# A change to a kernel

A Trainium2 kernel in raw Bass. Each change is traced through the code before it is run; then its result is given, and at the end why.

## The inputs

From the reference program:

~~~python
D_MODEL = 1024
BATCH = 1
SEQ = 256
DEPTH = 2
HEAD_DIM = 64
H_GDN = (3 * D_MODEL) // (8 * HEAD_DIM)
H_MOBA = D_MODEL // (4 * HEAD_DIM)
H_MLSTM = D_MODEL // HEAD_DIM - H_GDN - H_MOBA
W_GDN = H_GDN * HEAD_DIM
W_MOBA = H_MOBA * HEAD_DIM
W_MLSTM = H_MLSTM * HEAD_DIM
MIX_WIDTH = W_GDN + W_MOBA + W_MLSTM
CONV_WIDTH = 4
GDN_CHUNK = 64
MLSTM_CHUNK = 64
MOBA_BLOCK = 256
MOBA_TOPK = 3
MOBA_Q_BLOCK = 128
D_FF = 2816
N_SUB = 3
ALPHA = (2 * DEPTH) ** 0.25
BETA_INIT = (8 * DEPTH) ** -0.25
ADA_INIT = 0.1
LN_EPS = 1e-5
NORM_EPS = 1e-6
IN_SIZES = [3 * W_GDN, H_GDN, H_GDN, W_GDN,
            3 * W_MOBA,
            2 * W_MLSTM, W_MLSTM, H_MLSTM, H_MLSTM, W_MLSTM]
IN_SPLITS = [int(s) for s in np.cumsum(IN_SIZES)[:-1]]
D_IN = int(sum(IN_SIZES))
N_MEM = 256
DA_HEADS = 4
DA_HEAD_DIM = 64
DA_V_DIM = 2 * DA_HEAD_DIM
DA_WIDTH = DA_HEADS * DA_V_DIM
HG_HEADS = 4
HG_DK = 128
HG_DV = 128
HG_WIDTH = HG_HEADS * HG_DV
HG_CHUNK = 64
HG_MIN_FORGET = 1e-20
def setup_inputs(seed=0):
    out = dict(first_inputs(seed))
    for name, value in second_inputs(seed + 1).items():
        if name != "x":
            out[name + "_2"] = value
    return out
def setup_inputs(seed=0):
    import zlib
    import numpy as np
    out = dict(_drawn_inputs(seed))
    spreads = {}
    factors = {'gdn_norm': 25.454,
     'mlstm_i_bias': 64.0,
     'mlstm_norm': 7.145,
     'da_lambda_2': 3.352,
     'da_norm_g_2': 21.668,
     'hg_lb_fwd_2': 8.0,
     'hg_lb_bwd_2': 23.265,
     'hg_norm_g_2': 29.475,
     'conv_b_2': 6.688,
     'mem_2': 2.938,
     'w_mem_kv_2': 2.975}
    for name, (base, spread) in spreads.items():
        noise = np.random.default_rng([zlib.crc32(name.encode()), seed]).standard_normal(out[name].shape)
        drawn = base * np.exp(spread * noise) if base else spread * noise
        out[name] = __import__('jax').numpy.asarray(drawn.astype(out[name].dtype))
    for name, factor in factors.items():
        out[name] = (out[name] * factor).astype(out[name].dtype)
    return out
~~~

## The kernel

This version passes the check below. Parts that the changes do not touch are left out, as marked.

~~~python
import math
from contextlib import ExitStack
import numpy as np
import concourse.bass as bass
from concourse import mybir
F32 = mybir.dt.float32
F32R = mybir.dt.float32r
I32 = mybir.dt.int32
ALU = mybir.AluOpType
ACT = mybir.ActivationFunctionType
AX = mybir.AxisListType.X
ADD, SUB, MUL, MAX, MIN = ALU.add, ALU.subtract, ALU.mult, ALU.max, ALU.min
D = 1024
T = 256
FF = 2816
NF = FF // 128
ALPHA = 4 ** 0.25
CH = 2048
# ... lines 19 to 24 stand in the diff
        ("ada_b", 144), ("ln_g", 48), ("ln_b", 48), ("lin_g", 8), ("lin_b", 8), ("ln1_g", 16), ("ln1_b", 16),
        ("ln2_g", 16), ("ln2_b", 16), ("gconv", 72), ("mconv", 48), ("cw", 264), ("cb", 88), ("lbf", 8), ("lbb", 8),
# ... lines 27 to 32 left out
def mixer1_cols():
# ... lines 34 to 38 left out
    tm = [r(1152, 1164) + r(3468, 3480)]
# ... lines 40 to 44 left out
    out += [("tm", c) for c in tm[1:]]
    return out
def mixer2_cols():
# ... lines 48 to 53 stand in the diff
    def ffn(l, i):
        a = []
        for m in range(NF // 2):
            a += [("w13", l, i, 0, m), ("w13", l, i, 1, m)]
        return a
    wkv = [("wkv", l, n) for l in range(2) for n in range(4)]
# ... lines 60 to 78 stand in the diff
    return s
def weave(body, extra):
    out, n = [], 0
    for i, b in enumerate(body):
        out.append(b)
        while n < len(extra) * (i + 1) // len(body):
            out.append(extra[n])
            n += 1
    return out
# ... lines 88 to 93 left out
    S = np.zeros((len(SCHED), 128, CH), np.float32)
# ... lines 95 to 150 left out
    rows = []
# ... lines 152 to 158 left out
    cols = np.concatenate(rows, 0).T
    heads = np.zeros((2, 128, 2), np.float32)
# ... lines 161 to 166 left out
    vec = np.concatenate([a.reshape(-1, D) for a in (
        inp["ada_b"].reshape(2, 3, 3, D)[:, :, 2], inp["ln_g"], inp["ln_b"], inp["ln_in_g_2"][None], inp["ln_in_b_2"][None],
        inp["ln1_g_2"], inp["ln1_b_2"], inp["ln2_g_2"], inp["ln2_b_2"])], 0)
# ... lines 170 to 183 left out
VEC = dict(gate=0, ln_g=6, ln_b=12, lin_g=18, lin_b=19, ln1_g=20, ln1_b=22, ln2_g=24, ln2_b=26)
# ... lines 185 to 193 left out
class Queues:
    def __init__(self, nc, ctx):
        self.nc, self.ctx = nc, ctx
        self.sem, self.cnt, self.seen, self.q = {}, {}, {}, {}
        for e in ("pe", "dve", "act", "pool", "sp"):
            self.sem[e] = ctx.enter_context(nc.semaphore("s_" + e))
# ... lines 200 to 202 left out
    def op(self, e, fn, after, inc=True):
# ... lines 204 to 212 left out
    def dma(self, e, sem, out, in_, *after):
        if sem not in self.sem:
            self.sem[sem] = self.ctx.enter_context(self.nc.semaphore("d_" + sem))
            self.cnt[sem] = 0
        self.op(e, lambda g: g.dma_start(out, in_), after, inc=False)
        w, fn, _ = self.q[e][-1]
        self.q[e][-1] = (w, fn, (sem, 16))
        self.cnt[sem] += 16
        return (sem, self.cnt[sem])
    def wait(self, e, *after):
        self.op(e, None, after, inc=False)
    def now(self, *engines):
        return [(e, self.cnt[e]) for e in (engines or ("pe", "dve", "act", "pool")) if self.cnt[e]]
    def play(self, e, eng):
        for w, fn, inc in self.q[e]:
# ... lines 228 to 235 left out
        self.t, self.lo, self.hi, self.dep = t, lo, hi, dep
# ... lines 237 to 241 left out
    def get(self, shape, dt=F32, high=False):
        size = (int(np.prod(shape[1:])) * 4 + 31) // 32 * 32
        fr = sorted(self.free_)
        runs, i = [], 0
        while i < len(fr):
            j = i
            while j + 1 < len(fr) and fr[j + 1][0] == fr[j][1]:
                j += 1
            if fr[j][1] - fr[i][0] >= size:
                runs.append((fr[i][0], fr[j][1]))
            i = j + 1
        assert runs, ("full", shape, [(a, b - a) for a, b, _ in fr])
        lo = runs[-1][1] - size if high else runs[0][0]
        hi = lo + size
        dep, rest = [], []
        for a, b, t in fr:
            if b <= lo or a >= hi:
                rest.append((a, b, t))
                continue
            dep += t
            if a < lo:
                rest.append((a, lo, t))
            if b > hi:
                rest.append((hi, b, t))
        self.free_ = rest
        self.n += 1
        return Buf(self.nc.alloc_sbuf_tensor_at(f"t{self.n}", list(shape), dt, offset=lo), lo, hi, dep)
    def fits(self, shape):
        size = (int(np.prod(shape[1:])) * 4 + 31) // 32 * 32
        end, run = None, 0
        for a, b, _ in sorted(self.free_):
# ... lines 273 to 277 left out
    def put(self, buf, *after):
        self.free_.append((buf.lo, buf.hi, flat(after, [])))
# ... lines 280 to 283 left out
class Prog:
    def __init__(self, nc, ctx, dram):
        self.Q = Queues(nc, ctx)
        self.nc, self.dram = nc, dram
        self.M = Mem(nc, (nc.sbuf_base + 31) // 32 * 32, nc.sbuf_usable_end // 32 * 32)
# ... lines 289 to 294 left out
    def tt(self, e, out, a, b, o, *after):
        return self.Q.op(e, lambda g: g.tensor_tensor(out, a, b, o), after)
    def ts(self, e, out, a, s1, s2, o1, o2, *after):
        if s2 is None:
            return self.Q.op(e, lambda g: g.tensor_scalar(out, a, s1, None, o1), after)
        return self.Q.op(e, lambda g: g.tensor_scalar(out, a, s1, s2, o1, o2), after)
    def stt(self, out, a, s, b, o1, o2, *after):
        return self.Q.op("dve", lambda g: g.scalar_tensor_tensor(out=out, in0=a, scalar=s, in1=b, op0=o1, op1=o2), after)
    def act(self, out, a, f, *after, **k):
        return self.Q.op("act", lambda g: g.activation(out, a, f, **k), after)
# ... lines 305 to 314 left out
    def mm(self, out, l, r, start, stop, *after, inc=False, share=False):
        self.held += 1 + (l.dtype == F32)
        return self.Q.op("pe", lambda g: g.matmul(out, l, r, start=start, stop=stop, skip_group_check=share), after, inc=inc)
    def tr(self, out, a, *after, inc=False):
        self.held += 1
        n = a.shape[0]
        return self.Q.op("pe", lambda g: g.transpose(out, a, self.ident[0:n, 0:n]), after, inc=inc)
    def bank(self):
        i = next(i % 8 for i in range(self.pn, self.pn + 8) if self.pfree[i % 8] is not None)
        self.pn = i + 1
        t = self.pfree[i]
        self.pfree[i] = None
        return i, self.ps[i], t
    def done(self, i, *after):
        assert self.pfree[i] is None
        self.pfree[i] = flat(after, [])
    def mark(self, name):
        self.marks.append((name, self.held))
    def tap(self, name, ap, *after):
        if name in self.dram:
            self.xt_ = [self.xt_, self.Q.dma("sp", "tap", self.dram[name], ap, after, self.Q.now())]
    def start(self, first=0, last=None):
        Q, M = self.Q, self.M
        self.C = M.get([128, NCONST])
        self.COL = M.get([128, NROW])
        self.HD = M.get([128, 4])
        self.CV = M.get([128, 8])
        self.SC = M.get([128, 8])
        self.POS = M.get([128, 2], I32)
        self.X = M.get([128, 2, D])
        self.G = [M.get([128, D]) for _ in range(1)]
        self.ones = M.get([128, 128])
        self.AB = M.get([128, 16])
        self.acc = M.get([128, D])
        self.accfree = self.acct = None
        self.mod = [M.get([128, 3, 8]) for _ in range(2)]
        self.W = [M.get([128, CH]) for _ in range(NW)]
        self.H = [M.get([128, CH], F32R) for _ in range(NH)]
        self.L = [M.get([128, CH], F32R) for _ in range(NH)]
# ... lines 354 to 364 stand in the diff
        self.wfree = [[] for _ in range(NW)]
        self.hfree = [[] for _ in range(NH)]
        self.landed, self.ready, self.where = {}, {}, {}
        self.nd = self.np_ = self.nt = self.nh = self.rel = 0
        self.tasks = []
        self.lows = []
        self.pending = []
        self.gate_t = [[], []]
        self.mod_t = [{}, {}]
        self.tsc = self.act(self.SC[:, :], self.CV[:, :], ACT.Silu, self.tcv)
        for _ in range(NW):
# ... lines 376 to 384 left out
    def prepare(self):
# ... lines 386 to 394 left out
        else:
# ... lines 396 to 400 left out
            def low():
                t2 = self.tt("dve", self.L[h][:, 0:sz], self.W[w][:, 0:sz], self.H[h][:, 0:sz], SUB, t1)
                self.wfree[w] = [t1, t2]
                self.ready[n] = [t1, t2]
                self.load()
            self.lows.append(low)
            return
        self.load()
    def low(self):
# ... lines 410 to 418 stand in the diff
            self.nt += 1
        n = self.nt
        assert self.S[n] == what, (self.S[n], what)
# ... lines 422 to 427 left out
    def ahead(self, n, k):
        want = n
        while k and want + 1 < len(self.S):
            want += 1
            if self.S[want][0] != "ada":
                k -= 1
        while self.np_ <= min(want, len(self.S) - 1):
            if self.S[self.np_][0] != "ada" and self.nh - self.rel >= NH:
                assert self.np_ > n
                break
            self.prepare()
# ... lines 439 to 441 left out
    def beside(self, n=1):
        idle = 0
        while n and self.tasks and idle < len(self.tasks):
            g = self.tasks.pop(0)
            had = list(self.M.free_)
            r = next(g, "end")
            if r == "end":
                idle = 0
                continue
            self.tasks.append(g)
            if r == "wait":
                idle = idle + 1 if had == self.M.free_ else 0
            else:
# ... lines 455 to 460 stand in the diff
    def room(self, shape, dt=F32, **k):
# ... lines 462 to 475 stand in the diff
        Wv = rr(W[:, :], "p (k n) -> p k n", k=2)
        t = None
# ... lines 478 to 485 stand in the diff
        self.acct = t
        self.wfree[n % NW] = [t]
# ... lines 488 to 490 left out
        def columns():
# ... lines 492 to 502 left out
        def spread():
            xs = []
            for i in range(2):
                b, P, f = self.bank()
                s = slice(i * 512, i * 512 + 512)
                u = self.mm(P[:, :], self.ones[:, :], A[:, s], True, True, t, f, self.tones, inc=True)
                x = self.tt("dve", self.G[0][:, s], P[:, :], self.G[0][:, s], ADD, u, self.tgb)
                self.done(b, x)
# ... lines 511 to 517 stand in the diff
    def up(self, h, H, L, rd, xh, xl, xt, n, cb):
        Hv = rr(H[:, 0:8 * n], "p (k n) -> p k n", k=8)
        Lv = rr(L[:, 0:8 * n], "p (k n) -> p k n", k=8)
        for m in range(n // 128):
            b, P, f = self.bank()
            w = [rd, f]
            for k in range(8):
                w = [w, xt[k]]
                o = slice(m * 128, m * 128 + 128)
                self.mm(P[:, 0:T], Hv[:, k, o], xh[:, k, :], k == 0, False, w)
                self.mm(P[:, 0:T], Hv[:, k, o], xl[:, k, :], False, False)
                t = self.mm(P[:, 0:T], Lv[:, k, o], xh[:, k, :], False, k == 7, inc=k == 7)
                w = []
# ... lines 531 to 539 stand in the diff
        Lv = rr(L[:, 0:8 * n], "p (k n) -> p k n", k=8)
        for a in range(2):
            b, P, f = self.bank()
            w = [rd, f]
            for k in range(8):
                w = [w, xt[k]]
                o = slice(a * 128, a * 128 + 128)
                self.mm(P[:, 0:n], xh[:, k, o], Hv[:, k, :], k == 0, False, w)
                self.mm(P[:, 0:n], xh[:, k, o], Lv[:, k, :], False, False)
                t = self.mm(P[:, 0:n], xl[:, k, o], Hv[:, k, :], False, k == 7, inc=k == 7)
                w = []
# ... lines 551 to 586 stand in the diff
            t.append(self.Q.op("dve", lambda g, i=i: g.bn_stats(st[:, a, 4 + 6 * i:10 + 6 * i], r[:, a, i * 512:i * 512 + 512]), after))
# ... lines 588 to 604 stand in the diff
        w = self.abfree
        if mod is None:
            t1 = self.cp("dve", A, g, self.tc2, w)
            t2 = self.cp("dve", B, b, self.tc2, w)
            return [t1, t2]
        p, l, j = mod
        m = self.mod[p]
        tm = [v for k, v in self.mod_t[p].items()]
        t1 = self.tt("dve", A, g, m[:, 1, :], MUL, tm, self.tc2, w)
        t2 = self.tt("dve", B, b, m[:, 1, :], MUL, tm, self.tc2, w)
# ... lines 615 to 683 stand in the diff
        hh = M.get([128, NF, T], F32R)
        hl = M.get([128, NF, T], F32R)
        sa = M.get([128, 4, T])
        hf = M.get([128, 2, T])
        ht = {}
        sfree = [sa.dep] * 4
        hfr = [hf.dep] * 2
        late = []
# ... lines 692 to 694 left out
        for m in range(NF // 2):
# ... lines 696 to 701 left out
            def on_b(k, P, t):
# ... lines 703 to 707 left out
                def split():
                    t2 = self.cp("act", hh[:, f, :], hf[:, u, :], t1, hh.dep)
                    t3 = self.tt("dve", hl[:, f, :], hf[:, u, :], hh[:, f, :], SUB, t2, hl.dep)
# ... lines 711 to 714 left out
            h, H, L, rd = self.take(("w13", l, i, 0, m))
            self.up(h, H, L, rd, self.XH, self.XL, xt, 256, on_a)
            h, H, L, rd = self.take(("w13", l, i, 1, m))
            t = self.up(h, H, L, rd, self.XH, self.XL, xt, 256, on_b)
        flush()
# ... lines 720 to 730 stand in the diff
        hl = M.get([128, NF, T], F32R)
        ya = M.get([128, 4, T])
        yb = M.get([128, 2, T])
        hf = M.get([128, 2, T])
        ht = {}
        afree, bfree, hfr = [ya.dep] * 4, [yb.dep] * 2, [hf.dep] * 2
        late = []
# ... lines 738 to 747 left out
        for m in range(NF // 2):
# ... lines 749 to 757 left out
            def on_b(k, P, t):
# ... lines 759 to 764 left out
                def split():
                    t3 = self.cp("act", hh[:, f, :], hf[:, u, :], t2, hh.dep)
# ... lines 767 to 771 left out
            h, H, L, rd = self.take(("wup", l, 0, m))
            self.up(h, H, L, rd, self.XH, self.XL, xt, 256, on_a)
            h, H, L, rd = self.take(("wup", l, 1, m))
            t = self.up(h, H, L, rd, self.XH, self.XL, xt, 256, on_b)
        flush()
# ... lines 777 to 787 stand in the diff
        self.gate_bias(l, 1)
        cols = mixer1_cols()
        gt = M.get([128, 2, 128])
# ... lines 791 to 798 left out
        t1 = self.mset("pool", vx[:, :, :, :], 1.0, vx.dep)
        tg = {}
# ... lines 801 to 825 left out
        tm, mix, rows = {}, [], []
        late = []
# ... lines 828 to 844 left out
        for n, (kind, c) in enumerate(cols):
# ... lines 846 to 852 left out
            else:
# ... lines 854 to 870 left out
                te = self.tokmajor(h, H, L, rd, self.XH, self.XL, xt, w, tmcb)
        M.put(self.XH, te)
        M.put(self.XL, te)
        self.mark("mix.tasks")
# ... lines 875 to 888 stand in the diff
        mk = lambda s: M.get(s)
        RT, RB, RC, DC = mk([128, 2, 2, 128]), mk([128, T]), mk([128, T]), mk([128, 4])
        self.PSEL = mk([128, 9, 128])
# ... lines 892 to 894 left out
        A, B, y, e, gl, G, Mx, ir, dd = (mk([128, T + 1]) for _ in range(9))
        for t in (RB, RC, DC, A, B, y, Mx, ir):
            z.append(self.mset("pool", t[:, :], 0.0, t.dep))
        b, P, f = self.bank()
# ... lines 899 to 939 left out
        o.append(self.act(B[q1, w], Mx[q1, 1:T + 1], ACT.Exp, tM, scale=-1.0))
        t = self.act(y[q2, w], G[q0, w], ACT.Exp, tG)
        o.append(self.tt("dve", B[q2, w], y[q2, w], A[q2, w], MUL, t, tb))
        g4 = G[q1, w][:, 63:T:64]
# ... lines 944 to 950 stand in the diff
                t = self.tr(P[:, (2 * i + a) * 128:(2 * i + a) * 128 + 128], S[:, a * 128:a * 128 + 128], o, f, inc=i + a == 2)
        trt = self.cp("act", rr(RT[:, :, :, :], "p i a c -> p (i a c)"), P[:, :], t, RT.dep)
        self.done(b, trt)
        for x in (A, B, y, e, gl, G, Mx, ir, dd):
# ... lines 955 to 1004 left out
        tmp = yield from self.room([128, T])
        tf = tmp.dep
# ... lines 1007 to 1019 left out
        Q, M = self.Q, self.M
# ... lines 1021 to 1023 left out
        tn = []
# ... lines 1025 to 1157 left out
        ts_ = self.mset("pool", S2[:, :, :], 0.0, S2.dep)
# ... lines 1159 to 1197 left out
        mh, ml = mix
        sq = yield from self.room([128, 2, 384])
        ms = yield from self.room([128, 4, 6])
        tf = []
# ... lines 1202 to 1213 left out
        Q, M = self.Q, self.M
        S = yield from self.room([128, 4, 384])
# ... lines 1216 to 1246 left out
        mh, ml = mix
# ... lines 1248 to 1261 left out
    def mlstm(self, l, cq, tq, vx, so, ready, rows, mix, tm):
        Q, M = self.Q, self.M
# ... lines 1264 to 1276 left out
        b, P, f = self.bank()
# ... lines 1278 to 1286 left out
        ks = yield from self.room([128, 2, 384])
# ... lines 1288 to 1295 left out
        ts_ = self.mset("pool", Cx[:, :, :], 0.0, Cx.dep)
        tn = []
# ... lines 1298 to 1326 left out
        tf = []
        while not mix:
            yield "wait"
        mh, ml = mix
        for a in range(2):
# ... lines 1332 to 1345 left out
            tf.append(self.tt("dve", h6(hc[:, a, :]), h6(hc[:, a, :]), bc(s[:, a, 6, :], 64), MUL, t))
            yield
# ... lines 1348 to 1354 stand in the diff
        qs = M.get([128, 4, T])
        K2 = M.get([128, 2, 4, T])
# ... lines 1357 to 1362 left out
        R = {}
# ... lines 1364 to 1391 left out
        tmx, mix = {}, []
# ... lines 1393 to 1409 left out
        for n in range(18):
            h, H, L, rd = self.take(("win2", l, n))
# ... lines 1412 to 1418 left out
        while not M.fits([128, 12, T]):
            assert self.beside(), M.free_
        mh = M.get([128, 12, T], F32R, high=True)
        while not M.fits([128, 12, T]):
# ... lines 1423 to 1440 stand in the diff
        M.put(mf, t1, t2)
        xt = [[t1, t2]] * 8
        self.mkv = []
        for l in range(2):
# ... lines 1445 to 1447 left out
            for n in range(4):
                h, H, L, rd = self.take(("wkv", l, n))
# ... lines 1450 to 1460 left out
            ts_ = [Q.dma("pool", f"kv{l}", self.dram["kv"][l, :, 1024 * i:1024 * i + 1024], rr(b[:, :, :], "p k t -> p (k t)"), o)
# ... lines 1462 to 1470 left out
        Q, M = self.Q, self.M
# ... lines 1472 to 1485 left out
    def hg_levels(self, l, lb, qs, K2, B2, tq, tf, R):
        Q, M = self.Q, self.M
        lo = 2.0 ** -63
        E = M.get([128, 2, 4, T])
# ... lines 1490 to 1511 left out
        A = M.get([128, 8, 128])
# ... lines 1513 to 1533 left out
        todo.append(lambda t=t: meet(KL[1], qs, self.ident, [t, tq], 1))
# ... lines 1535 to 1564 left out
        Q, M = self.Q, self.M
        A, ta, tk, tb, E = R["attn"]
# ... lines 1567 to 1596 left out
        for _ in range(6):
# ... lines 1598 to 1623 left out
        tf = []
        while not mix:
            yield "wait"
        mh, ml = mix
# ... lines 1628 to 1660 left out
    def rotary(self):
        Q, M = self.Q, self.M
        self.CS = M.get([128, 2, 2, 8])
        z = M.get([128, 2, 4, 8])
        p = M.get([128, 2])
        t = self.cp("dve", p[:, :], self.POS[:, :], self.tpos, p.dep)
        out = []
        c1 = 6.28125
        c2 = float(np.float32(np.round((2 * math.pi - c1) * 2 ** 20) / 2 ** 20))
        c3 = 2 * math.pi - c1 - c2
        big = 1.5 * 2 ** 23
        for a in range(2):
            x, k, r, y = (z[:, a, i, :] for i in range(4))
            t1 = self.ts("dve", x, self.freq, p[:, a:a + 1], None, MUL, None, t, self.tc, z.dep)
            t2 = self.ts("dve", k, x, 1 / (2 * math.pi), None, MUL, None, t1)
            t2 = self.ts("dve", k, k, big, None, ADD, None, t2)
            t2 = self.ts("dve", k, k, -big, None, ADD, None, t2)
            t2 = self.stt(r, k, -c1, x, MUL, ADD, t2)
            t2 = self.stt(r, k, -c2, r, MUL, ADD, t2)
            t2 = self.stt(r, k, -c3, r, MUL, ADD, t2)
            t2 = self.ts("dve", r, r, 3.1415925, -3.1415925, MIN, MAX, t2)
            out.append(self.act(self.CS[:, 1, a, :], r, ACT.Sin, t2, self.CS.dep))
            t3 = self.ts("dve", y, r, -1.0, None, MUL, None, t2)
            t3 = self.tt("dve", y, y, r, MAX, t3)
            t3 = self.ts("dve", y, y, -1.0, math.pi / 2, MUL, ADD, t3)
            out.append(self.act(self.CS[:, 0, a, :], y, ACT.Sin, t3, self.CS.dep))
        M.put(z, out)
        M.put(p, out)
        self.tcs = out
# ... lines 1690 to 1696 left out
        Q, M = self.Q, self.M
# ... lines 1698 to 1707 left out
        tm = yield from self.room([128, 2, 4, 16, 8])
# ... lines 1709 to 1773 left out
        tf = []
        while not mix:
            yield "wait"
        mh, ml = mix
# ... lines 1778 to 1790 left out
    def memory(self, l, xq, tx, mix, tmx):
        Q, M = self.Q, self.M
# ... lines 1793 to 1798 left out
        mh, ml = mix
# ... lines 1800 to 1833 left out
        back.pop(0)()
        for x in (pp, mx, pT, xq, mk, mv):
# ... lines 1836 to 1847 stand in the diff
        out = []
        for f in range(8):
# ... lines 1850 to 1853 left out
            t3 = self.tt("dve", self.XL[:, f, :], tmp[:, s, :], self.XH[:, f, :], SUB, t2, t1, self.XL.dep)
            tf[s] = t3
            out.append([t1, t3])
        self.mod_t[p] = {"free": out}
# ... lines 1858 to 1884 stand in the diff
        g, b = ROW[n + "_g"] + 8 * i, ROW[n + "_b"] + 8 * i
# ... lines 1886 to 1915 stand in the diff
        Q.wait("sp", t)
def build(nc, dram, keep=None):
    ctx = ExitStack()
    with ctx:
# ... lines 1920 to 1928 left out
        def _(e):
            p.Q.play("sp", e)
        @block.tensor
        def _(e):
            p.Q.play("pe", e)
        @block.vector
        def _(e):
# ... lines 1936 to 1942 left out
def kernel(**inputs):
# ... lines 1944 to 1950 left out
    dram = {k[3:]: nc.dram_tensor(k, v.shape, _mybir.dt.from_np(v.dtype), kind="ExternalInput").ap() for k, v in arrays.items()}
    out = nc.dram_tensor("out_0", (2, 128, D), F32, kind="ExternalOutput").ap()
    dram["out"] = out
    dram["kv"] = nc.dram_tensor("kv", (2, 128, 2048), F32, kind="Internal").ap()
# ... lines 1955 to 1957 left out
~~~

## The check

Each version is built for the chip and then run in the instruction-level simulator with its race detector on. The run must end, and the outputs must be finite and agree with the reference within bounds. A version can fail by a data race, a semaphore race, a deadlock, NaN or inf, wrong values, a read of memory that it has not written, or a refusal by the build. The simulator fills memory that was never written with NaN and refuses most reads of bytes that still belong to an earlier tile.

## Change 1, to the kernel above

~~~diff
--- before.py
+++ after.py
@@ -19,6 +19,8 @@
 NW = 4
 NH = 3
 NEG = -1e30
+GATE_PAUSE = 5
+STEPS = 1
 def row_index():
     at, n = {}, 0
     for name, rows in (
@@ -48,6 +50,8 @@
     r = lambda a, b: list(range(a, b))
     order = [1536, 2048, 2560, 3072, 3584, 0, 512, 1024, 4096]
     return [r(o + h, o + h + 256) for o in order for h in (0, 256)]
+ADA = {(0, 0): [(0, 1), (0, 2)], (0, 1): [], (0, 2): [(1, 0), (1, 1)], (1, 0): [(1, 2)], (1, 1): [], (1, 2): []}
+WOUT2 = [2, 3, 4, 5, 0, 1]
 def schedule():
     s = []
     ada = lambda l, j, v: [("ada", l, j, v, q) for q in range(4)]
@@ -60,19 +64,19 @@
     s += weave(ada(0, 0, 0) + ada(0, 0, 1), wkv)
     for l in range(2):
         for j in range(3):
-            nxt = (l, j + 1) if j < 2 else (l + 1, 0)
-            late = ada(*nxt, 0) + ada(*nxt, 1) if nxt[0] < 2 else []
-            gate = ada(l, j, 2)
+            extra = ada(l, j, 2)
+            for nl, nj in ADA[l, j]:
+                extra += ada(nl, nj, 0) + ada(nl, nj, 1)
             if j == 1:
                 body = [("win", l, n) for n in range(len(mixer1_cols()))]
-                tail = [("wout", l, k) for k in range(4)]
-                s += weave(body, gate + late) + tail
+                s += weave(body, extra) + [("wout", l, k) for k in range(4)]
             else:
-                s += weave(ffn(l, j // 2), gate + late)
-                s += [("w2", l, j // 2, k) for k in range(NF // 2)]
+                w2 = [("w2", l, j // 2, k) for k in range(NF // 2)]
+                n = len(extra) * 2 // 3
+                s += weave(ffn(l, j // 2), extra[:n]) + weave(w2[:8], extra[n:]) + w2[8:]
     for l in range(2):
         s += [("win2", l, n) for n in range(18)]
-        s += [("wout2", l, k) for k in range(6)]
+        s += [("wout2", l, k) for k in WOUT2]
         for m in range(NF // 2):
             s += [("wup", l, 0, m), ("wup", l, 1, m)]
         s += [("wdn", l, k) for k in range(NF // 2)]
@@ -354,11 +358,16 @@
         const = lambda k: self.C[:, CW[k][0]:CW[k][0] + CW[k][1]]
         self.ident, self.neg, self.causal, self.lvl, self.both = (const(k) for k in ("ident", "neg", "causal", "lvl", "both"))
         self.ones64, self.rmask, self.freq, self.sgn, self.mhalf = (const(k) for k in ("ones64", "rmask", "freq", "sgn", "mhalf"))
-        self.tc = Q.dma("act", "c", self.C[:, :], self.dram["cst"])
+        self.tcv = Q.dma("act", "cv", self.CV[:, :], self.dram["c"])
+        self.memf = M.get([128, 8, T])
+        self.xf = M.get([128, 8, T])
+        self.tmf = Q.dma("act", "mem", self.memf[:, :, :], self.dram["memT"])
         self.tc2 = Q.dma("act", "c2", self.COL[:, :], self.dram["cols"])
-        self.th = Q.dma("act", "h", self.HD[:, :], self.dram["heads"])
-        self.tcv = Q.dma("act", "cv", self.CV[:, :], self.dram["c"])
-        self.tpos = Q.dma("act", "pos", self.POS[:, :], self.dram["pos"])
+        self.txf = Q.dma("act", "xf", self.xf[:, :, :], self.dram["xT"])
+        self.tc = Q.dma("pool", "c", self.C[:, :], self.dram["cst"])
+        self.th = Q.dma("pool", "h", self.HD[:, :], self.dram["heads"])
+        self.tpos = Q.dma("pool", "pos", self.POS[:, :], self.dram["pos"])
+        self.xt_ = [Q.dma("pool", "x", self.X[:, a, :], self.dram["x"][a]) for a in range(2)][-1:]
         self.tones = self.mset("pool", self.ones[:, :], 1.0)
         self.S = SCHED[first:last]
         self.first = first
@@ -410,9 +419,7 @@
         while self.lows:
             self.lows.pop(0)()
     def take(self, what):
-        pend, self.pending = self.pending, []
-        for f in pend:
-            f()
+        self.settle(2)
         while self.S[self.nt][0] == "ada":
             while self.np_ <= self.nt:
                 self.prepare()
@@ -455,6 +462,17 @@
                 idle = 0
                 n -= 1
         return idle == 0
+    def need(self, made):
+        def of(k):
+            while k not in made:
+                assert self.beside()
+            return made[k]
+        return of
+    def once(self, first, fin):
+        def run(banks):
+            first()
+            return fin(banks)
+        return run
     def finish_tasks(self):
         while self.tasks:
             assert self.beside() or not self.tasks, ([(g.gi_code.co_name, g.gi_yieldfrom.gi_frame.f_lineno) for g in self.tasks], [(a, b - a) for a, b, _ in sorted(self.M.free_)])
@@ -462,14 +480,19 @@
         while not self.M.fits(shape):
             yield "wait"
         return self.M.get(shape, dt, **k)
+    def settle(self, age=0):
+        pend, self.pending = self.pending, []
+        for n, f in pend:
+            if n + 1 >= age:
+                f()
+            else:
+                self.pending.append((n + 1, f))
     def flush(self):
         while self.nt < len(self.S) and self.S[self.nt][0] == "ada":
             while self.np_ <= self.nt:
                 self.prepare()
             self.nt += 1
-        pend, self.pending = self.pending, []
-        for f in pend:
-            f()
+        self.settle()
     def ada_chunk(self, n, c, W):
         _, l, j, v, q = c
         A = self.acc
@@ -478,8 +501,7 @@
         for i in range(2):
             k = 2 * q + i
             if k == 0:
-                while self.pending:
-                    self.pending.pop(0)()
+                self.settle()
                 t = self.ts("dve", A[:, :], Wv[:, i, :], self.SC[:, 0:1], None, MUL, None, self.landed[n], self.tsc, self.accfree)
             else:
                 t = self.stt(A[:, :], Wv[:, i, :], self.SC[:, k:k + 1], A[:, :], MUL, ADD, t or self.acct, self.landed[n])
@@ -511,7 +533,7 @@
                 xs.append(self.ts("dve", self.G[0][:, s], self.G[0][:, s], 1.0, 0.5 if j != 1 else 1.0, ADD, MUL, x))
             self.gate_t[0] = xs
             self.accfree = [u]
-        self.pending.append(columns if v < 2 else spread)
+        self.pending.append((0, columns if v < 2 else spread))
     def gate_bias(self, l, j):
         self.tgb = self.Q.dma("pool", "gb", self.G[0][:, :], self.dram["vec"][VEC["gate"] + l * 3 + j:VEC["gate"] + l * 3 + j + 1, :].to_broadcast([128, D]),
                               self.gate_free)
@@ -531,9 +553,9 @@
             self.done(b, cb(m, P, t))
             self.low()
             if m < n // 128 - 1:
-                self.beside()
+                self.beside(STEPS)
         self.release(h, t)
-        self.beside()
+        self.beside(STEPS)
         return t
     def tokmajor(self, h, H, L, rd, xh, xl, xt, n, cb):
         Hv = rr(H[:, 0:8 * n], "p (k n) -> p k n", k=8)
@@ -551,36 +573,46 @@
             self.done(b, cb(a, P, t))
             self.low()
             if a == 0:
-                self.beside()
+                self.beside(STEPS)
         self.release(h, t)
-        self.beside()
+        self.beside(STEPS)
         return t
-    def down(self, keys, nk, hh, hl, ht):
-        B = [self.bank() for _ in range(4)]
-        w = {i: B[i][2] for i in range(4)}
-        last = max(0, len(keys) - NH)
+    def down(self, keys, ks, hh, hl, ht, fin, tail=NH):
+        B = [list(self.bank()) for _ in range(4)]
+        last = max(0, len(keys) - tail)
         groups = [[c] for c in range(last)] + [list(range(last, len(keys)))]
+        k0, k1 = ks[0], ks[-1]
         for group in groups:
             got = [self.take(keys[c]) for c in group]
             for a in range(2):
-                for c, (h, H, L, rd) in zip(group, got):
+                for i, (c, (h, H, L, rd)) in enumerate(zip(group, got)):
                     Hv = rr(H[:, :], "p (k n) -> p k n", k=2)
                     Lv = rr(L[:, :], "p (k n) -> p k n", k=2)
                     for kk in range(2):
-                        k = 2 * c + kk
+                        k = ks[2 * c + kk]
                         xh, xl = hh[:, k, a * 128:a * 128 + 128], hl[:, k, a * 128:a * 128 + 128]
                         for n in range(2):
                             P = B[2 * a + n][1]
                             s = slice(n * 512, n * 512 + 512)
-                            self.mm(P[:, :], xh, Hv[:, kk, s], k == 0, False, rd, ht(k), w[2 * a + n])
+                            self.mm(P[:, :], xh, Hv[:, kk, s], k == k0, False, rd, ht(k), B[2 * a + n][2] if k == k0 else None)
                             self.mm(P[:, :], xh, Lv[:, kk, s], False, False)
-                            t = self.mm(P[:, :], xl, Hv[:, kk, s], False, k == nk - 1, inc=(k == nk - 1) or (kk == 1 and n == 1))
-                            if k == nk - 1:
-                                w[2 * a + n] = t
+                            t = self.mm(P[:, :], xl, Hv[:, kk, s], False, k == k1, inc=(k == k1) or (kk == 1 and n == 1))
+                            if k == k1:
+                                B[2 * a + n][2] = t
                     if a == 1:
                         self.release(h, t)
+                        if len(group) > 1 and i < len(group) - 1:
+                            self.ahead(self.np_ - 1, 1)
+                            self.low()
+                    if len(group) > 1 and a == 1 and i == len(group) - 2:
+                        next(fin)
+                if len(group) > 1 and a == 0:
+                    fin = fin(B)
+                    next(fin)
                 self.low()
-        return [(B[i][0], B[i][1], w[i]) for i in range(4)]
+        for out in fin:
+            pass
+        return out
     def stats(self, r, st, a, *after):
         t = []
         for i in range(2):
@@ -588,17 +620,6 @@
         t = self.Q.op("dve", lambda g: g.bn_aggr(st[:, a, 0:2], st[:, a, 4:16]), t)
         t = self.ts("pool", st[:, a, 2:3], st[:, a, 1:2], 1e-5, None, ADD, None, t)
         return self.tt("pool", st[:, a, 3:4], st[:, a, 2:3], self.mhalf[:, 0:1], ALU.pow, t, self.tc)
-    def norm(self, r, st, a, tr, g, b, tgb, fast=False):
-        if a == 0:
-            t = self.ts("dve", r[:, a, :], r[:, a, :], st[:, a, 0:1], st[:, a, 3:4], SUB, MUL, tr)
-        else:
-            t = self.ts("dve", st[:, a, 2:3], st[:, a, 0:1], st[:, a, 3:4], -1.0, MUL, MUL, tr)
-            t = self.act(r[:, a, :], r[:, a, :], ACT.Identity, t, scale=st[:, a, 3:4], bias=st[:, a, 2:3])
-        def affine():
-            e = "dve" if fast else "pool"
-            t1 = self.tt(e, self.X[:, a, :], r[:, a, :], g, MUL, t, tgb, self.xfree)
-            return self.tt(e, self.X[:, a, :], self.X[:, a, :], b, ADD, t1)
-        return t, affine
     def fold(self, cols):
         A, B = self.AB[:, 0:8], self.AB[:, 8:16]
         g, b, mod = cols
@@ -615,69 +636,91 @@
         t2 = self.tt("dve", B, B, m[:, 0, :], ADD, t2)
         self.mod_t[p] = {"free": [t1, t2]}
         return [t1, t2]
-    def to_cols(self, r, tr, tab):
-        tmp = self.M.get([128, 2, T])
-        self.XH = self.M.get([128, 8, T], F32R, high=True)
-        self.XL = self.M.get([128, 8, T], F32R, high=True)
-        tf = [tmp.dep, tmp.dep]
-        out = []
-        for f in range(8):
+    def to_cols(self, r, a, tr, tab, out):
+        tmp, XH, XL = self.tmp, self.XH, self.XL
+        c = slice(a * 128, a * 128 + 128)
+        for f in range(0, 8, 2):
             b, P, fr = self.bank()
+            for i in range(2):
+                u = self.tr(P[:, i * 128:i * 128 + 128], r[:, a, (f + i) * 128:(f + i) * 128 + 128], tr, fr, self.tc, inc=i == 1)
+            s = f // 2 % 2
+            t1, t2 = [], []
+            for i in range(2):
+                A, B = self.AB[:, f + i:f + i + 1], self.AB[:, 8 + f + i:9 + f + i]
+                t1.append(self.act(XH[:, f + i, c], P[:, i * 128:i * 128 + 128], ACT.Identity, u, tab, XH.dep, scale=A, bias=B))
+            for i in range(2):
+                A, B = self.AB[:, f + i:f + i + 1], self.AB[:, 8 + f + i:9 + f + i]
+                t2.append(self.ts("dve", tmp[:, s, i, :], P[:, i * 128:i * 128 + 128], A, B, MUL, ADD, t1, u, tab, tmp.dep, self.tmpf[s]))
+            t3 = self.tt("dve", XL[:, f:f + 2, c], tmp[:, s, :, :], XH[:, f:f + 2, c], SUB, t2, t1, XL.dep)
+            self.tmpf[s] = t3
+            self.done(b, t1, t2)
+            for i in range(2):
+                out[f + i] += [t1, t3]
+    def half_norm(self, R, src, st, a, ts_, dep):
+        t1 = self.ts("dve", st[:, a, 2:3], st[:, a, 0:1], st[:, a, 3:4], -1.0, MUL, MUL, ts_)
+        t1 = self.act(R[:, a, 0:512], src[:, a, 0:512], ACT.Identity, t1, dep, scale=st[:, a, 3:4], bias=st[:, a, 2:3])
+        t2 = self.ts("dve", R[:, a, 512:D], src[:, a, 512:D], st[:, a, 0:1], st[:, a, 3:4], SUB, MUL, ts_, dep)
+        return [t1, t2]
+    def post(self, gate, rows, cols, again=None):
+        Q, M = self.Q, self.M
+        def run(banks):
+            self.settle()
+            self.mark("post")
+            R = M.get([128, 2, D])
+            n_gb = 4 if again else 2
+            GB = M.get([128, n_gb, D])
+            st = M.get([128, 2, 16])
+            rws = rows + (again or [])
+            tg = [Q.dma("pool", "lg", GB[:, i, :], self.dram["vec"][r:r + 1, :].to_broadcast([128, D]), GB.dep, Q.now("dve")) for i, r in enumerate(rws)]
+            out = [[] for _ in range(8)]
+            if cols is not None:
+                tab = self.fold(cols)
+                self.tmp = M.get([128, 2, 2, 128])
+                self.tmpf = [None, None]
+                self.XH = M.get([128, 8, T], F32R, high=True)
+                self.XL = M.get([128, 8, T], F32R, high=True)
+            X, xt, free = self.X, [], []
             for a in range(2):
-                u = self.tr(P[:, a * 128:a * 128 + 128], r[:, a, f * 128:f * 128 + 128], tr[a], fr, self.tc, inc=a == 1)
-            s = f % 2
-            A, B = self.AB[:, f:f + 1], self.AB[:, 8 + f:9 + f]
-            t1 = self.act(self.XH[:, f, :], P[:, 0:T], ACT.Identity, u, tab, self.XH.dep, scale=A, bias=B)
-            t2 = self.ts("dve", tmp[:, s, :], P[:, 0:T], A, B, MUL, ADD, u, tab, tf[s], t1)
-            t3 = self.tt("dve", self.XL[:, f, :], tmp[:, s, :], self.XH[:, f, :], SUB, t2, t1, self.XL.dep)
-            tf[s] = t3
-            self.done(b, t1, t2)
-            out.append([t1, t3])
-        self.abfree = out
-        self.M.put(tmp, out)
-        return out
-    def post(self, banks, gate, rows, cols, last=False):
-        self.mark("post")
-        Q, M = self.Q, self.M
-        R = M.get([128, 2, D])
-        GB = M.get([128, 2, D])
-        st = M.get([128, 2, 16])
-        tg = [Q.dma("pool", "lg", GB[:, i, :], self.dram["vec"][rows[i]:rows[i] + 1, :].to_broadcast([128, D]), GB.dep, Q.now("dve")) for i in range(2)]
-        ts_ = []
-        for i, (b, P, t) in enumerate(banks):
-            a, n = divmod(i, 2)
-            s = slice(n * 512, n * 512 + 512)
-            if gate:
-                t = self.tt("dve", R[:, a, s], P[:, :], self.G[0][:, s], MUL, t, self.gate_t[0], R.dep)
-                self.done(b, t)
-                t = self.stt(R[:, a, s], self.X[:, a, s], ALPHA, R[:, a, s], MUL, ADD, t, self.xt_)
-            else:
-                t = self.stt(R[:, a, s], self.X[:, a, s], ALPHA, P[:, :], MUL, ADD, t, self.xt_, R.dep)
-                self.done(b, t)
-            ts_.append(t)
-            if n == 1:
+                ts_ = []
+                for n in range(2):
+                    b, P, t = banks[2 * a + n]
+                    s = slice(n * 512, n * 512 + 512)
+                    if gate:
+                        t = self.tt("dve", R[:, a, s], P[:, :], self.G[0][:, s], MUL, t, self.gate_t[0], R.dep)
+                        self.done(b, t)
+                        t = self.stt(R[:, a, s], X[:, a, s], ALPHA, R[:, a, s], MUL, ADD, t, self.xt_)
+                    else:
+                        t = self.stt(R[:, a, s], X[:, a, s], ALPHA, P[:, :], MUL, ADD, t, self.xt_, R.dep)
+                        self.done(b, t)
+                    ts_.append(t)
                 ts_.append(self.stats(R, st, a, ts_, st.dep))
+                free += ts_
+                tn = self.half_norm(R, R, st, a, ts_, None)
+                e = "dve" if again or cols is None else "pool"
+                t = self.tt(e, X[:, a, :], R[:, a, :], GB[:, 0, :], MUL, tn, tg)
+                t = self.tt(e, X[:, a, :], X[:, a, :], GB[:, 1, :], ADD, t)
+                if again:
+                    ts_ = self.stats(X, st, a, t, tn)
+                    tn = self.half_norm(R, X, st, a, ts_, t)
+                    t = self.tt("pool", X[:, a, :], R[:, a, :], GB[:, 2, :], MUL, tn, tg)
+                    t = self.tt("pool", X[:, a, :], X[:, a, :], GB[:, 3, :], ADD, t)
+                xt.append(t)
                 if a == 0:
-                    self.ahead(self.np_ - 1, 1)
-                    self.low()
-        self.gate_free = ts_
-        self.xfree = ts_
-        tn, tx = [], []
-        if cols is not None:
-            tab = self.fold(cols)
-        for a in range(2):
-            t1, t2 = self.norm(R, st, a, ts_, GB[:, 0, :], GB[:, 1, :], tg, fast=cols is None)
-            tn.append(t1)
-            tx.append(t2)
-        self.xt_ = [f() for f in tx]
-        out = None
-        if cols is not None:
-            out = self.to_cols(R, tn, tab)
-        M.put(R, Q.now())
-        M.put(GB, Q.now())
-        M.put(st, Q.now())
-        return out
-    def ffn1(self, l, i, xt):
+                    yield
+                if cols is not None:
+                    self.to_cols(R, a, tn, tab, out)
+                if a == 0:
+                    yield
+            self.gate_free = free
+            self.xt_ = xt
+            if cols is not None:
+                self.abfree = out
+                M.put(self.tmp, out)
+            for b in (R, GB, st):
+                M.put(b, Q.now())
+            yield out
+        return run
+    def ffn1(self, l, i, xt, fin):
         self.mark("ffn1")
         M = self.M
         self.gate_bias(l, 2 * i)
@@ -720,11 +763,11 @@
         M.put(self.XH, t)
         M.put(self.XL, t)
         self.mark("w2")
-        banks = self.down([("w2", l, i, k) for k in range(NF // 2)], NF, hh, hl, lambda k: ht[k])
+        out = self.down([("w2", l, i, k) for k in range(NF // 2)], range(NF), hh, hl, lambda k: ht[k], fin)
         for b in (hh, hl, sa, hf):
             M.put(b, self.Q.now())
-        return banks
-    def ffn2(self, l, xt):
+        return out
+    def ffn2(self, l, xt, fin):
         self.mark("ffn2")
         M = self.M
         hh = M.get([128, NF, T], F32R)
@@ -777,11 +820,11 @@
         M.put(self.XH, t)
         M.put(self.XL, t)
         self.mark("wdn")
-        banks = self.down([("wdn", l, k) for k in range(NF // 2)], NF, hh, hl, lambda k: ht[k])
+        out = self.down([("wdn", l, k) for k in range(NF // 2)], range(NF), hh, hl, lambda k: ht[k], fin)
         for b in (hh, hl, ya, yb, hf):
             M.put(b, self.Q.now())
-        return banks
-    def mixer1(self, l, xt):
+        return out
+    def mixer1(self, l, xt, fin):
         self.mark("mixer1")
         Q, M = self.Q, self.M
         COL = self.COL
@@ -875,14 +918,17 @@
         mh = M.get([128, 8, T], F32R, high=True)
         ml = M.get([128, 8, T], F32R, high=True)
         mix += [mh, ml]
-        self.finish_tasks()
-        for b in (*rows[0][:4], gt, self.PSEL):
-            M.put(b, Q.now())
+        while 1 not in tm:
+            assert self.beside()
         self.mark("mix.wout")
-        banks = self.down([("wout", l, k) for k in range(4)], 8, mh, ml, lambda k: tm[k])
+        def end():
+            self.finish_tasks()
+            for b in (*rows[0][:4], gt, self.PSEL):
+                M.put(b, Q.now())
+        out = self.down([("wout", l, k) for k in range(4)], range(8), mh, ml, self.need(tm), self.once(end, fin), 2)
         M.put(mh, Q.now("pe"))
         M.put(ml, Q.now("pe"))
-        return banks
+        return out
     def gate_rows(self, l, gt, tg):
         Q, M = self.Q, self.M
         z = []
@@ -944,7 +990,8 @@
         t = self.tt("dve", ir[q1, 0:4], g4, Mx[q1, 0:T:64], ADD, r, o)
         t = self.tt("dve", ir[q1, 4:8], ir[q1, 0:4], Mx[q1, 64:T + 1:64], SUB, t)
         tdc = self.act(DC[q1, :], ir[q1, 4:8], ACT.Exp, t)
-        yield
+        for _ in range(GATE_PAUSE):
+            yield
         b, P, f = self.bank()
         for i, S in enumerate((A, B)):
             for a in range(2):
@@ -1348,7 +1395,7 @@
         yield from self.to_mix(hc, tf, 5, lambda i: self.COL[:, ROW["mnorm"] + 3 * l + i:ROW["mnorm"] + 3 * l + i + 1], mh, ml, tm, 3)
         for b in (nd, hc, sq, s, so):
             M.put(b, Q.now())
-    def mixer2(self, l, xt):
+    def mixer2(self, l, xt, fin):
         self.mark("mixer2")
         Q, M = self.Q, self.M
         XH, XL = self.XH, self.XL
@@ -1423,18 +1470,19 @@
             assert self.beside(), M.free_
         mix += [mh, M.get([128, 12, T], F32R, high=True)]
         mh, ml = mix
-        self.finish_tasks()
+        while 5 not in tmx:
+            assert self.beside()
         self.mark("wout2")
-        banks = self.down([("wout2", l, k) for k in range(6)], 12, mh, ml, lambda k: tmx[k])
+        ks = [2 * k + i for k in WOUT2 for i in range(2)]
+        out = self.down([("wout2", l, k) for k in WOUT2], ks, mh, ml, self.need(tmx), self.once(self.finish_tasks, fin), 2)
         M.put(mh, Q.now("pe"))
         M.put(ml, Q.now("pe"))
-        return banks
+        return out
     def memory_kv(self):
         Q, M = self.Q, self.M
-        mf = M.get([128, 8, T])
+        mf, t = self.memf, self.tmf
         eh = M.get([128, 8, T], F32R)
         el = M.get([128, 8, T], F32R)
-        t = Q.dma("act", "mem", mf[:, :, :], self.dram["memT"], mf.dep)
         fl = lambda b: rr(b[:, :, :], "p k t -> p (k t)")
         t1 = self.cp("act", fl(eh), fl(mf), t, eh.dep)
         t2 = self.tt("dve", fl(el), fl(mf), fl(eh), SUB, t1, el.dep)
@@ -1836,12 +1884,10 @@
             M.put(x, Q.now())
     def first_input(self, p, l, j):
         Q, M = self.Q, self.M
-        xf = M.get([128, 8, T])
+        xf, tx = self.xf, self.txf
         tmp = M.get([128, 2, T])
         self.XH = M.get([128, 8, T], F32R, high=True)
         self.XL = M.get([128, 8, T], F32R, high=True)
-        tx = Q.dma("act", "xf", xf[:, :, :], self.dram["xT"], xf.dep)
-        self.xt_ = [Q.dma("act", "x", self.X[:, a, :], self.dram["x"][a]) for a in range(2)][-1:]
         tm = [v for k, v in self.mod_t[p].items() if k != "free"]
         A, B = self.mod[p][:, 1, :], self.mod[p][:, 0, :]
         tf = [tmp.dep] * 2
@@ -1858,27 +1904,6 @@
         M.put(xf, out)
         M.put(tmp, out)
         return out
-    def renorm(self, cols):
-        self.mark("renorm")
-        Q, M = self.Q, self.M
-        R = M.get([128, 2, D])
-        GB = M.get([128, 2, D])
-        st = M.get([128, 2, 16])
-        v = VEC["lin_g"]
-        tg = [Q.dma("pool", "lg", GB[:, i, :], self.dram["vec"][v + i:v + i + 1, :].to_broadcast([128, D]), GB.dep) for i in range(2)]
-        tab = self.fold(cols)
-        tn, tx = [], []
-        for a in range(2):
-            ts_ = self.stats(self.X, st, a, self.xt_, st.dep)
-            t = self.ts("dve", R[:, a, :], self.X[:, a, :], st[:, a, 0:1], st[:, a, 3:4], SUB, MUL, ts_, R.dep)
-            t1 = self.tt("pool", self.X[:, a, :], R[:, a, :], GB[:, 0, :], MUL, t, tg)
-            tx.append(self.tt("pool", self.X[:, a, :], self.X[:, a, :], GB[:, 1, :], ADD, t1))
-            tn.append(t)
-        self.xt_ = tx
-        out = self.to_cols(R, tn, tab)
-        for b in (R, GB, st):
-            M.put(b, Q.now())
-        return out
     def rowsof(self, n, i):
         return [VEC[n + "_g"] + i, VEC[n + "_b"] + i]
     def colsof(self, n, i):
@@ -1886,30 +1911,26 @@
         return self.COL[:, g:g + 8], self.COL[:, b:b + 8]
     def run(self, until=None):
         Q = self.Q
-        self.gate_free = self.xfree = self.abfree = None
+        self.gate_free = self.abfree = None
         self.start()
         self.memory_kv()
         self.flush()
         xt = self.first_input(0, 0, 0)
+        self.rotary()
         for l in range(2):
-            banks = self.ffn1(l, 0, xt)
-            xt = self.post(banks, True, self.rowsof("ln", 3 * l), (*self.colsof("ln", 3 * l), ((3 * l + 1) % 2, l, 1)))
+            xt = self.ffn1(l, 0, xt, self.post(True, self.rowsof("ln", 3 * l), (*self.colsof("ln", 3 * l), ((3 * l + 1) % 2, l, 1))))
             self.tap(f"x{3 * l}", self.X[:, :, :], self.xt_)
-            banks = self.mixer1(l, xt)
-            xt = self.post(banks, True, self.rowsof("ln", 3 * l + 1), (*self.colsof("ln", 3 * l + 1), ((3 * l + 2) % 2, l, 2)))
+            xt = self.mixer1(l, xt, self.post(True, self.rowsof("ln", 3 * l + 1), (*self.colsof("ln", 3 * l + 1), ((3 * l + 2) % 2, l, 2))))
             self.tap(f"x{3 * l + 1}", self.X[:, :, :], self.xt_)
-            banks = self.ffn1(l, 1, xt)
-            cols = (*self.colsof("ln", 3 * l + 2), (1, 1, 0)) if l == 0 else None
-            xt = self.post(banks, True, self.rowsof("ln", 3 * l + 2), cols)
-            self.tap(f"x{3 * l + 2}", self.X[:, :, :], self.xt_)
-        self.rotary()
-        xt = self.renorm((*self.colsof("lin", 0), None))
+            if l == 0:
+                fin = self.post(True, self.rowsof("ln", 2), (*self.colsof("ln", 2), (1, 1, 0)))
+            else:
+                fin = self.post(True, self.rowsof("ln", 5), (*self.colsof("lin", 0), None), self.rowsof("lin", 0))
+            xt = self.ffn1(l, 1, xt, fin)
         for l in range(2):
-            banks = self.mixer2(l, xt)
-            xt = self.post(banks, False, self.rowsof("ln1", l), (*self.colsof("ln1", l), None))
+            xt = self.mixer2(l, xt, self.post(False, self.rowsof("ln1", l), (*self.colsof("ln1", l), None)))
             self.tap(f"y{2 * l}", self.X[:, :, :], self.xt_)
-            banks = self.ffn2(l, xt)
-            xt = self.post(banks, False, self.rowsof("ln2", l), (*self.colsof("ln2", l), None) if l == 0 else None, last=l == 1)
+            xt = self.ffn2(l, xt, self.post(False, self.rowsof("ln2", l), (*self.colsof("ln2", l), None) if l == 0 else None))
             self.tap(f"y{2 * l + 1}", self.X[:, :, :], self.xt_)
         for a in range(2):
             t = Q.dma("sp", "out", self.dram["out"][a], self.X[:, a, :], self.xt_)
~~~

### Trace

1. Hunks in order.
- Constants `GATE_PAUSE`, `STEPS`.
- `ADA`, `WOUT2`, `schedule`: the shift and scale chunks (v=0,1) of (0,2), (1,1) and (1,2) move to earlier stages; in the `ffn` stages the extras past `len(extra) * 2 // 3` are woven into `w2[:8]`; `wout2` order becomes 2,3,4,5,0,1.
- `start`: `memf`, `xf` allocated early; DMAs on semaphores `c`, `h`, `pos`, `x` move to the pool queue.
- `take`, `need`, `once`, `settle`, `flush`, `ada_chunk`: `pending` entries carry an age; touches `acc`, `mod`, `G[0]`.
- `up`, `tokmajor`: `beside(STEPS)`, same count.
- `down`: four PSUM banks, `ks` order, `fin` driven inside the last group.
- `norm` removed; `to_cols`, `half_norm`, `post` rewritten: `R`, `GB`, `st`, `tmp`, `XH`, `XL`, semaphore `lg`.
- `ffn1`, `ffn2`, `mixer1`, `mixer2`: pass `fin`; the mixers run tasks during `down`.
- `gate_rows`: five yields.
- `memory_kv`, `first_input`: use the early DMAs.
- `renorm` removed; `run` merges it through `again` and calls `rotary` early.

2. The `mod` buffers. `self.mod` has two entries. `fold` receives parity `(3 * l + 1) % 2`, `(3 * l + 2) % 2` and `(1, 1, 0)`, so stage (l,j) lives in `mod[(3l+j) % 2]`: (0,0)→0, (0,1)→1, (0,2)→0, (1,0)→1, (1,1)→0, (1,2)→1. The writer `columns` (lines 492 to 502) is left out; `first_input(0, 0, 0)` and the fold calls agree with that parity.

3. Stage (0,0). `ADA[0,0] = [(0,1),(0,2)]`: extras are 4 + 8 + 8 = 20, n = 13 in the `w13` body, 7 in `w2[:8]`. (0,1) goes to mod[1], (0,2) to mod[0]. mod[0] was last read by `first_input`, which sets `self.mod_t[p] = {"free": out}` before `ffn1`. The post of (0,0) folds mod[1] = (0,1); the post of `mixer1` folds mod[0] = (0,2). Both are written by then, since all 7 late chunks precede `w2[8]` and `run` begins with `self.settle()`.

4. Stage (0,2). `ADA[0,2] = [(1,0),(1,1)]`: (1,0) goes to mod[1], free since the fold in step 3; (1,1) goes to mod[0], free since the mixer's fold. The post of (0,2) folds `(1, 1, 0)`, the post of (1,0) folds parity 4 % 2 = 0, holding (1,1). Correct contents in both.

5. Stage (1,0). `ADA[1,0] = [(1,2)]` writes mod[1], whose (1,0) values were folded at the post of (0,2). The post of `mixer1(1)` folds parity 5 % 2 = 1. No stage overwrites an unread entry.

6. Delayed `pending`. An entry pushed at age 0 is skipped by the next `settle(2)` (0+1 < 2) and runs on the one after. Can `acc` be overwritten first? The next group's `k == 0` calls `self.settle()` with age 0, which runs everything, and the `ts` then waits on `self.accfree`. The gate `spread` comes from the first four extras, after `gate_bias` has been called on entry, provided lookahead does not prepare all four gate chunks in the previous stage. In `ffn1` the weave of 13 over 22 puts the first extra after body 1; `ahead` stops at `nh - rel >= NH`, so it reaches at most three weight chunks, one ada chunk. For `mixer1` extra is 4 over the whole body, further still.

7. `down`, `ffn` case: 11 keys, `last` = 8, final group [8,9,10], three H slots of NH = 3. After a=0, `fin(B)` is created and `next` runs post's a=0 half to the first yield; `B[0][2]`, `B[1][2]` were set at k = 21. At a=1, i=1 equals `len(group) - 2`: second `next` emits `to_cols` for a=0. The closing `for` runs a=1 and reads `B[2]`, `B[3]` set at i=2. Banks: 0,1 of B are returned by `done`, so `to_cols` has six to rotate; each is returned in the same trip. With `tail` 2, i=0 equals `len(group) - 2`, giving the same three steps. `ahead` after `release` adds only DVE and ACT work that waits on already queued matmuls, so no cycle forms.

8. PSUM flags. Each bank holds one group of 512 fp32; `start` is `k == k0`, with k0 = 4 for `wout2` (`ks` = 4..11, 0..3), which is the first matmul issued; k1 = 3 is the last. Key `WOUT2[c]` pairs with `ks[2c+kk]` = 2·WOUT2[c]+kk, the right rows. The bank-free wait stays on the first matmul.

9. `need`. Tasks run while four banks are held, leaving four. Whether a task holds more than four across yields lies in left-out lines. `once` finishes all tasks before `post` allocates.

10. `half_norm` and neighbours. `st[:, a, 2:3]` is rewritten after `ts_`, which includes the pool `pow` that read it. ACT writes `R[:, a, 0:512]`, DVE writes 512:D, disjoint. The write of `X[:, a, :]` lost `xfree` but waits on `tn`, which waits on `ts_`, containing the `stt` reads of that half. With `again`: `stats(X, st, a, t, tn)` rewrites `st` after `tn`, its readers; the second `half_norm` overwrites `R` after `t`, whose chain read `R`; the pool write of `X` waits on the new `tn`, which follows the stats. `R.dep` is on the first write in both branches, `st.dep` on `stats`.

11. `to_cols`. ACT and DVE on one bank: the Trainium skill, "PSUM — Partial Sum Buffer", states two engines on a bank collide even on reads; `t2` waits on the whole list `t1`, closing it. `tmp[:, s]` reuse waits on `tmpf[s]`, carried across halves. `out[f+i]` collects both halves. `tab` is formed before either half; `fold` waits on `abfree` from the previous post.

12. Semaphore `lg`. Two or four DMAs share it with no wait between them; consumers wait on the full list `tg`, so the highest value, 16 per DMA. The dedup in `op` is left out. The Trainium skill, "DMA: Bandwidth & Descriptors", warns that a partial count is unsafe; the full count is used here, and the next batch waits on `Q.now("dve")` and `GB.dep`. Semaphore `x` is waited at 32 through `[-1:]`.

13. SBUF space. `post` now allocates while `hh`, `hl`, `sa`, `hf` are still held: 22528·2 + 4096 + 2048 = 51200 bytes. Post adds R 8192, GB 16384 (`again`), st 128, tmp 2048, XH and XL 16384: 43136. Persistent: W 32768, H and L 49152, X 8192, G 4096, acc 4096, ones 512: 98816, plus COL about 3.2 KiB and C of unseen size. Sum 193152 plus those, against about 208 KiB usable = 212992, leaving about 16 KiB for C and fragmentation. `NCONST` is left out, so the total cannot be closed. `CS`, allocated earlier, is 128 bytes.

14. Early reads. `rotary` waits on `tpos` and `tc`; `memory_kv` on `tmf`; `first_input` on `txf`. `memf` and `xf` are fresh allocations, so dropping `.dep` loses nothing. Pool DMAs are plain copies without cast.

15. Weighing. No printed line yields a certain fault. The open points are the space peak in step 13 and bank supply in step 9, both possible build failures resting on unseen lines. The riskiest new access is the write of `X[:, a, :]` without `xfree`, closed by `tn` in `self.tt(e, X[:, a, :], R[:, a, :], GB[:, 0, :], MUL, tn, tg)`. The forecast is a pass.

Verdict before the run: it passes the check (chance of passing: 62 in 100).

### Result

The version passed the check.

## Why change 1 passed

A near version failed with a data race:

~~~text
PsumBankConflict: PSUM bank conflict (core 0): DVE READ(ps0) and the earlier Activation READ(ps0) both use PSUM bank 0, partitions 0-31, and nothing orders them: the earlier instruction is Activation instruction #124 and engine DVE is only synchronized with Activation instructions through #122.
Prior Instruction I-20976 : ACT Activation out=[dt.float32r@t46_94_set+256:[[2048, 128], [1, 128]]] in=[dt.float32@ps0_set+128:[[512, 128], [1, 128]], dt.float32@t10_58_set+9:[[16, 128], [1, 1]], dt.float32@t10_58_set+1:[[16, 128], [1, 1]], 0] func=ActivationFunctionType.Identity  update:S[s_act]++1
[cut]
~~~

From that version to this one:

~~~diff
--- before.py
+++ after.py
@@ -648,7 +648,8 @@
             for i in range(2):
                 A, B = self.AB[:, f + i:f + i + 1], self.AB[:, 8 + f + i:9 + f + i]
-                p = P[:, i * 128:i * 128 + 128]
-                t1.append(self.act(XH[:, f + i, c], p, ACT.Identity, u, tab, XH.dep, scale=A, bias=B))
-                t2.append(self.ts("dve", tmp[:, s, i, :], p, A, B, MUL, ADD, u, tab, tmp.dep if f < 4 and a == 0 else self.tmpf[s]))
+                t1.append(self.act(XH[:, f + i, c], P[:, i * 128:i * 128 + 128], ACT.Identity, u, tab, XH.dep, scale=A, bias=B))
+            for i in range(2):
+                A, B = self.AB[:, f + i:f + i + 1], self.AB[:, 8 + f + i:9 + f + i]
+                t2.append(self.ts("dve", tmp[:, s, i, :], P[:, i * 128:i * 128 + 128], A, B, MUL, ADD, t1, u, tab, tmp.dep, self.tmpf[s]))
             t3 = self.tt("dve", XL[:, f:f + 2, c], tmp[:, s, :, :], XH[:, f:f + 2, c], SUB, t2, t1, XL.dep)
             self.tmpf[s] = t3
~~~

The most fragile place is the rewritten `to_cols`. One bank `P` now holds two transposed 128-column blocks, and both ACT and DVE read both blocks. The rule comes from the Trainium skill, "PSUM — Partial Sum Buffer": two engines on one bank and quadrant at once collide, reads against reads included, even on disjoint columns. The message applies the same rule.

In the near version each trip issued an `act` and a `ts` on `p`, and the `ts` waited on `u`, `tab` and the `tmp` token but on no `t1`. The message names an ACT `Identity` reading `ps0_set+128` and writing float32r, which fits the `i == 1` write of `XH[:, f + i, c]`. The DVE reader is not printed; it is likely one of the two `ts` of that trip. DVE was synchronized only through ACT #122, short of #124.

This version issues both `act` first, and every `ts` carries the whole list: `MUL, ADD, t1, u, tab, tmp.dep, self.tmpf[s]`. For the first `ts`, a wait on its own block's `act` alone would leave the second block's `act` unordered on the same bank (not run). `self.done(b, t1, t2)` keeps the next transposes off the bank until both engines finish. The kernel before the change was protected by the trailing `t1` in `tf[s], t1`.

On a chip. No chip run of this version is shown, and a pass in the simulator leaves that open.

The trace in hindsight. Step 11 decided it: it closed the bank conflict with `t2` waiting on the whole list `t1`. The last step ranked the `X` write as riskiest; the near version failed in `to_cols`.

Step 7, "`to_cols` has six to rotate": true for a=0 only; at a=1 post has returned all four banks of `B`, so eight are free. The same step's "adds only DVE and ACT work" is not supported: `ahead` calls `prepare`, which is partly left out and whose printed lines also call `self.load()`.

The result settles the doubts of steps 9 and 13: the build found banks and space. The sums 51200, 43136, 98816 and 193152 recount correctly.

Steps 2, 6, 9, 12 and 13 rested on left-out lines: `columns`, the mixer column count and `take`'s lookahead, the tasks' banks, `op`, the sizes of `C` and `COL`.

To carry over. When a change packs several column blocks into one PSUM bank that both ACT and DVE read, check that each DVE read is ordered, one way or the other, with every ACT read of that bank and quadrant, not only the one on its own columns.
